# A change to a kernel

A Trainium2 kernel in raw Bass. Each change is traced through the code before it is run; then its result is given, and at the end why.

## The inputs

From the reference program:

~~~python
D_MODEL = 1024
BATCH = 1
SEQ = 256
DEPTH = 2
CHUNK = 64
N_A_LAYERS = DEPTH // 2
N_B_LAYERS = DEPTH - N_A_LAYERS
MIX_WIDTH = D_MODEL
MEM_TOKENS = 256
MEM_HEADS = 4
MEM_WIDTH = D_MODEL // 4
MEM_HEAD_DIM = MEM_WIDTH // MEM_HEADS
A_WIDTH = MIX_WIDTH - MEM_WIDTH
A_HEADS = 4
A_HEAD_DIM = A_WIDTH // A_HEADS
A_CONV = 4
B_HEAD_DIM = 64
B_HEADS = A_WIDTH // B_HEAD_DIM
B_WIDTH = B_HEADS * B_HEAD_DIM
BAND_CHUNKS = 9
BAND = BAND_CHUNKS * CHUNK
KV_PAD = BAND - CHUNK
MAX_REL = 128
REL_SIZE = MAX_REL + CHUNK
D_FF = ((8 * D_MODEL // 3 + 127) // 128) * 128
FFN_CONV = 3
A_IN = 4 * A_WIDTH + 2 * A_HEADS + MEM_WIDTH
B_IN = B_WIDTH + MEM_WIDTH
EPS = 1e-6
GRID_W = 64
CTX_LEN = 256
NA_HEADS = 8
NA_HEAD_DIM = 64
NA_WIDTH = NA_HEADS * NA_HEAD_DIM
NA_KH = 8
NA_KW = 16
HG_HEADS = 4
HG_KEY_DIM = 128
HG_VAL_DIM = 128
HG_KEY = HG_HEADS * HG_KEY_DIM
HG_VAL = HG_HEADS * HG_VAL_DIM
HG_CHUNK = 32
D_FF_2 = 2816
CONV_W = 3
N_EVEN = (DEPTH + 1) // 2
N_ODD = DEPTH // 2
def setup_inputs(seed=0):
    out = dict(first_inputs(seed))
    for name, value in second_inputs(seed + 1).items():
        if name != "x":
            out[name + "_2"] = value
    return out
def setup_inputs(seed=0):
    import zlib
    import numpy as np
    out = dict(_drawn_inputs(seed))
    spreads = {}
    factors = {'a_conv_b': 6.293,
     'ffn_conv_b': 3.687,
     'norm_mix_w_2': 4.556,
     'norm_ffn_w_2': 5.873,
     'na_rpb_2': 8.0,
     'hg_lb_logits_2': 8.0,
     'hg_norm_w_2': 8.0,
     'od_conv_b_2': 64.0,
     'ffn_conv_b_2': 8.0,
     'final_norm_w_2': 8.228}
    for name, (base, spread) in spreads.items():
        noise = np.random.default_rng([zlib.crc32(name.encode()), seed]).standard_normal(out[name].shape)
        drawn = base * np.exp(spread * noise) if base else spread * noise
        out[name] = __import__('jax').numpy.asarray(drawn.astype(out[name].dtype))
    for name, factor in factors.items():
        out[name] = (out[name] * factor).astype(out[name].dtype)
    return out
~~~

## The kernel

This version passes the check below. Parts that the changes do not touch are left out, as marked.

~~~python
import concourse.bass as bass
from concourse import mybir
from contextlib import ExitStack
FP = mybir.dt.float32
FR = mybir.dt.float32r
U32 = mybir.dt.uint32
ACT = mybir.ActivationFunctionType
ALU = mybir.AluOpType
AXX = mybir.AxisListType.X
P = 128
D = 1024
KB = D // P
T = 256
# ... lines 14 to 54 left out
        self.unit, self.kind, self.half, self.src = unit, kind, half, src
        self.number, self.banked = number, banked
def plan():
    jobs, unit, number, banked, last, ada, seen, split = {}, 0, 0, 0, [], {}, 0, [0]
# ... lines 59 to 71 left out
        jobs[name] = out
# ... lines 73 to 78 left out
JOBS, NU, LAST, ADA, SPLIT = plan()
# ... lines 80 to 111 left out
def build(nc, io, out):
    JN = JOBS
    with ExitStack() as ctx:
        def sb(name, shape, dt=FP):
            return ctx.enter_context(nc.sbuf_tensor(name, shape, dt))
# ... lines 117 to 123 left out
        h_hi = sb("h_hi", [P, KB, 512], FR)
        h_lo = sb("h_lo", [P, KB, 512], FR)
        mix_hi = sb("mix_hi", [P, KB, T], FR)
        mix_lo = sb("mix_lo", [P, KB, T], FR)
        hd_hi = sb("hd_hi", [P, 2, T], FR)
        hd_lo = sb("hd_lo", [P, 2, T], FR)
        vec = sb("vec", [P, NVEC])
        con = sb("con", [P, NCON])
        ones = sb("ones", [P, P])
        gw = sb("gw", [P, KB, 8])
        lb = sb("lb", [P, 4, 2, HGH])
# ... lines 135 to 140 stand in the diff
        arena = sb("arena", [P, arena_floats])
        def area(at, *shape):
            n = 1
            for s in shape:
                n *= s
            assert at + n <= arena_floats, (at, n)
            a = arena[:, at:at + n]
            if len(shape) == 1:
                return a
            if len(shape) == 2:
                return a.rearrange("p (a b) -> p a b", b=shape[1])
            return a.rearrange("p (a b c) -> p a b c", b=shape[1], c=shape[2])
# ... lines 153 to 180 left out
        g_tm = area(12416, 2, 8)
        g_col = area(12432, 2, 4)
        m_sel = area(12440, 4, P)
# ... lines 184 to 189 stand in the diff
        bqm = area(6656, 2, T)
        band = area(7168, BH, 384)
        ctxx = area(0, KB, T)
# ... lines 193 to 214 left out
        def vc(name, c=0, n=1):
            at = VECS[name][0] + c
            return vec[:, at:at + n]
# ... lines 218 to 225 left out
        Dn = [psum(f"D{i}") for i in range(4)]
# ... lines 227 to 241 left out
        T_B = memory_tiles(1, bqm, (b_p, b_t), "b_qm") + \
# ... lines 243 to 251 left out
        WIDE = ([Dn[0], Dn[1], L[1]], [Dn[2], Dn[3]], [N0[:, 0:T], L[0][:, 0:T]])
        ld = {n: sem(f"ld_{n}") for n in ("x", "mem", "vec", "con", "gate", "ctx", "band", "nbias", "hcons")}
# ... lines 254 to 256 left out
        job_done, job_evac = sem("job_done"), sem("job_evac")
        out_done = sem("out_done")
# ... lines 259 to 265 stand in the diff
            "at_sc", "at_max", "at_exp", "at_nrm", "at_tp", "at_pt", "at_o", "bias_ready", "hgf_sig", "hgq_silu",
# ... lines 267 to 273 stand in the diff
        def evacuated(name):
            j = JOBS[name][0]
            return j.banked
        def stored(name):
            return JOBS[name][-1].banked + 1
        def used(v):
            return raw_used[v % RING], v // RING + 1
        def finished(name):
            return JOBS[name][-1].number + 1
        block = ctx.enter_context(nc.Block())
        @block.sync
        def _(sp):
# ... lines 286 to 296 left out
            for k in range(KB):
                sp.wait_ge(R["t_done"], KB * N_FINAL + k + 1)
# ... lines 299 to 301 left out
        def _(gp):
            def windows(ap, pattern):
                return bass.AP(tensor=ap.tensor, offset=ap.offset, ap=pattern)
            nc.gpsimd.memset(ones[:], 1.0).then_inc(R["ones_set"], 1)
# ... lines 306 to 311 left out
            gp.wait_ge(R["rs_done"], 3)
# ... lines 313 to 320 left out
            gp.wait_ge(R["h_lo_done"], KB * 7)
            gp.dma_start(t[:].rearrange("p k n -> p (k n)")[:, 0:1536], io["hcons"]).then_inc(ld["hcons"], 16)
            gp.wait_ge(R["mix_lo_done"], MIX["hg"])
            gp.dma_start(nbias, io["nax"]).then_inc(ld["nbias"], 16)
        @block.scalar
        def _(act):
            A = nc.scalar
            made, stats, applied, copied = [0], [0], [0], [0]
            def hi(v):
# ... lines 330 to 332 left out
                A.activation(whi[v % RING][:], raw[v % RING][:], ACT.Copy).then_inc(unit_hi, 1)
            def rows_out():
                name, j = MODS[copied[0]]
                act.wait_ge(*used(j.unit))
                if copied[0]:
                    act.wait_ge(R["ada_turned"], copied[0])
                A.activation(ada_row[:], m_rows, ACT.Copy).then_inc(R["ada_out"], 1)
                copied[0] += 1
            def upto(v):
                while made[0] <= min(v, NU - 1):
                    if made[0] not in ADA_UNITS:
                        hi(made[0])
                    made[0] += 1
            def jobs(name, after=None):
                for n, j in enumerate(JOBS[name]):
                    upto(j.unit + 2)
                    if after:
                        act.wait_ge(job_evac, j.banked + 1)
                        after(n, j)
            def square(src, i):
                A.activation(sq[:, 2 * i:2 * i + 2, :], src[:, 2 * i:2 * i + 2, :], ACT.Square) \
                    .then_inc(R["sq_done"], 1)
            def root():
                stats[0] += 1
                act.wait_ge(R["rv_done"], stats[0])
                A.activation(rs[:], var[:], ACT.Sqrt).then_inc(R["rs_done"], 1)
            def stat(src, ready):
                for i in range(4):
                    act.wait_ge(*ready(i))
                    square(src, i)
                root()
            def apply(shift=None, col=0, before=None):
                base = KB * applied[0]
                applied[0] += 1
                if before:
                    act.wait_ge(job_done, before)
                for k in range(KB):
                    act.wait_ge(R["t_done"], base + k + 1)
                    dst = h_hi[:, k, col:col + T]
                    if shift is None:
                        A.activation(dst, t[:, k, :], ACT.Copy).then_inc(R["h_hi_done"], 1)
                    else:
# ... lines 375 to 380 stand in the diff
                for i in range(n + 5):
                    if i < n:
# ... lines 383 to 386 left out
                        A.activation(a["p"][g % 3][:, 0:a["w"]], SB_[g % len(SB_)][:, 0:a["w"]], ACT.Exp,
# ... lines 388 to 407 left out
                    if kind == 1 and j in after:
                        act.wait_ge(job_evac, j.banked + 1)
                        after[j]()
            def ffn(name, f, func):
                j0, u0, b0 = JOBS[name][0].number, JOBS[name][0].unit, JOBS[name][0].banked
                def wh(r, i):
                    s = (u0 + r) % RING
                    act.wait_ge(raw_full[s], i * 16 + 16 * ((u0 + r) // RING + 1))
                    act.wait_ge(job_done, i * 3 + (j0 + r - RING + 1))
                    A.activation(whi[s][:], raw[s][:], ACT.Copy).then_inc(unit_hi, 1)
                def gate(i):
                    act.wait_ge(job_evac, i * 2 + (b0 + 1))
                    A.activation(f_s, f_y, func).then_inc(R["ffn_act"], 1)
                def hidden(i, down):
                    act.wait_ge(job_evac, i * 2 + (b0 + 2))
                    if down is not None:
                        act.wait_ge(job_done, down)
                    A.activation(hd_hi[:], f_h, ACT.Copy).then_inc(R["hdh_done"], 1)
                upto(u0 + 2)
                gate(0)
                upto(u0 + 3)
                hidden(0, None)
                upto(u0 + 4)
                gate(1)
                upto(u0 + 5)
                upto(u0 + 6)
                hidden(1, j0 + 5)
                with act.Fori(2, NI - 1) as i:
                    wh(1, i)
                    gate(i)
                    wh(2, i)
                    wh(3, i)
                    hidden(i, i * 3 + (j0 + 2))
                made[0] = u0 + 3 * (NI - 1) + 1
                i = NI - 1
                upto(u0 + 3 * i + 1)
                gate(i)
                upto(u0 + 3 * i + 2)
                upto(u0 + 3 * i + 3)
                hidden(i, i * 3 + (j0 + 2))
                upto(u0 + 3 * i + 4)
# ... lines 449 to 454 left out
            A.activation(h_hi[:, :, T:512], t[:], ACT.Copy).then_inc(R["ctx_hi"], 1)
# ... lines 456 to 460 left out
            A.activation(sc[:].rearrange("p k n -> p (k n)"), vc("cc", 0, 16), ACT.Silu).then_inc(R["cc_ready"], 1)
# ... lines 462 to 465 left out
            def q_silu(n, j):
                dst = (aq if n < 3 else ak)[:, 2 * (n % 3):2 * (n % 3) + 2, :]
                A.activation(dst, m_y[n % 2], ACT.Silu).then_inc(R["q_silu"], 1)
            def o_sig(n, j):
                dst = ao[:, 2 * n:2 * n + 2, :]
                A.activation(dst, dst, ACT.Sigmoid).then_inc(R["o_sig"], 1)
# ... lines 472 to 474 left out
            A.activation(g_row[0:4, 2, :], g_row[0:4, 2, :], ACT.Exp).then_inc(R["gate_e"], 1)
            act.wait_ge(R["gate_e"], 1)
            A.activation(g_row[0:4, 2, :], g_row[0:4, 2, :], ACT.Ln, bias=1.0).then_inc(R["gate_l"], 1)
            jobs("a_qk", lambda n, j: q_silu(n + 2, j))
            act.wait_ge(R["row_ready"], 1)
            A.activation(g_row[0:4, 5, :], g_row[0:4, 5, :], ACT.Exp, scale=-1.0).then_inc(R["em_exp"], 1)
            def output_gate(n):
                j = JOBS["a_o"][n]
                act.wait_ge(job_evac, j.banked + 1)
# ... lines 484 to 486 left out
            for h in range(MH + 1):
                if h < MH:
# ... lines 489 to 491 left out
                    A.activation(m_e, m_arg, ACT.Exp).then_inc(R["ml_e"], 1)
# ... lines 493 to 495 left out
                if h:
# ... lines 497 to 500 left out
                    A.activation(m_sq[:, 0, :], Dn[2][:, 0:T], ACT.Square).then_inc(R["ml_sq"], 1)
# ... lines 502 to 509 left out
            upto(JOBS["mv1"][0].unit)
            act.wait_ge(R["ml_rv"], MH)
            A.activation(m_v, m_v, ACT.Sqrt).then_inc(R["ml_rs"], 1)
            for i in range(2):
                act.wait_ge(R["ml_h"], 4 * i + 4)
                A.activation(mix_hi[:, 3 * i:3 * i + 3, :], m_hm[:, 3 * i:3 * i + 3, :], ACT.Copy) \
# ... lines 516 to 542 stand in the diff
            def silu(a):
                A.activation(a, a, ACT.Silu).then_inc(R["hgq_silu"], 1)
            def of(name, half=0):
                act.wait_ge(job_evac, JOBS[name][half].banked + 1)
# ... lines 547 to 551 left out
            A.activation(lb[:, 0:2], lb[:, 0:2], ACT.Exp).then_inc(R["lb_exp"], 1)
            for e in range(2 * HGH + 2):
                s = e % 2
                if e < 2 * HGH:
                    act.wait_ge(R["hg_fg"], e + 1)
                    A.activation(s_b[s], s_fg[s], ACT.Ln).then_inc(R["hg_g"], 1)
                if 0 < e <= 2 * HGH:
# ... lines 559 to 561 left out
                    A.activation(s_kt.rearrange("p a b -> p (a b)"), Dn[1][:], ACT.Copy).then_inc(R["hg_kdt"], 1)
                    rows_out()
                if e < 2 * HGH:
# ... lines 565 to 567 left out
                    A.activation(s_q[s], s_b[s][:, 0:T], ACT.Exp).then_inc(R["hg_e"], 1)
                    A.activation(s_k[s], s_b[s][:, 0:T], ACT.Exp, scale=-1.0).then_inc(R["hg_e"], 1)
                    ends = s_b[s][:, CH - 1:T:CH] if s == 0 else s_b[s][:, 0:T:CH]
                    A.activation(s_dec[s][:], ends, ACT.Exp).then_inc(R["hg_e"], 1)
                    act.wait_ge(R["hg_bd"], e + 1)
                    A.activation(s_bd[s], s_bd[s], ACT.Exp).then_inc(R["hg_e"], 1)
# ... lines 574 to 595 left out
                if e >= 2 and e % 2 == 0:
                    h = e // 2 - 1
                    act.wait_ge(R["hg_o"], e)
                    A.activation(hf[1][:, h, 0:T], N0[:, 0:T], ACT.Copy).then_inc(R["hg_sq"], 1)
                    A.activation(hf[0][:, h, 0:T], N0[:, 0:T], ACT.Square).then_inc(R["hg_sq"], 1)
                if e >= 3 and e % 2 == 1:
                    h = (e - 3) // 2
                    act.wait_ge(R["hg_rv"], h + 1)
                    A.activation(rs[:], var[:], ACT.Sqrt).then_inc(R["hg_rs"], 1)
# ... lines 605 to 618 left out
            def o_round(n, j):
                if n % 2:
                    act.wait_ge(R["od_h"], n // 2 + 1)
                    A.activation(mix_hi[:, n - 1:n + 1, :], ocv, ACT.Copy).then_inc(R["mix_hi_done"], 1)
# ... lines 623 to 629 left out
        def _(dve):
            V = nc.vector
            steps, made, stats, applied, rounded = [0], [0], [0], [0], [0]
            def step(ins):
                ins.then_inc(dve_step, 1)
                steps[0] = steps[0] + 1
            def sync():
                dve.wait_ge(dve_step, steps[0])
# ... lines 638 to 641 left out
            def upto(v):
                while made[0] <= min(v, NU - 1):
                    if made[0] not in ADA_UNITS:
                        lo(made[0])
                    made[0] += 1
            def bank(j):
                return L[j.banked % 2]
            def jobs(name, evac, after={}):
                for n, j in enumerate(JOBS[name]):
                    upto(j.unit + 2)
                    dve.wait_ge(job_done, j.number + 1)
                    evac(n, j, bank(j)).then_inc(job_evac, 1)
                    if n in after:
                        after[n]()
            def pair(ap):
                return ap.rearrange("p (a b) -> p a b", b=T)
            def stat(dim=D):
                dve.wait_ge(R["ss_done"], stats[0] + 1)
                stats[0] += 1
                step(V.tensor_scalar(var[:], N0[:, 0:T], 1.0 / dim, EPS, ALU.mult, ALU.add))
                sync()
                V.reciprocal(var[:], var[:]).then_inc(R["rv_done"], 1)
            def apply(g, src=None, dst=None, shift=None, col=0, before=None, to_h=True):
                src = x if src is None else src
                dst = t if dst is None else dst
                dve.wait_ge(R["rs_done"], stats[0])
                if before:
                    dve.wait_ge(job_done, before)
                for k in range(KB + 1):
                    if k < KB:
                        V.scalar_tensor_tensor(dst[:, k, :], src[:, k, :], g(k), rs[:], ALU.mult, ALU.mult) \
                            .then_inc(R["t_done"], 1)
                    if to_h and k:
                        q = k - 1
                        dve.wait_ge(R["h_hi_done"], rounded[0] + q + 1)
                        a, b = h_lo[:, q, col:col + T], h_hi[:, q, col:col + T].bitcast(FP)
                        if shift is None:
                            V.tensor_tensor(a, t[:, q, :], b, ALU.subtract).then_inc(R["h_lo_done"], 1)
                        else:
                            V.scalar_tensor_tensor(a, t[:, q, :], shift(q), b, ALU.add, ALU.subtract) \
                                .then_inc(R["h_lo_done"], 1)
# ... lines 683 to 688 stand in the diff
                        if n == 0:
                            ins = V.tensor_scalar(y[:, c, :], src[:, c, :], w(c), bias(c), ALU.mult, ALU.add)
                        else:
                            a, b = (0, T - o) if o > 0 else (-o, T)
                            d = y[:, c, o:T] if o > 0 else y[:, c, 0:T + o]
                            ins = V.scalar_tensor_tensor(d, src[:, c, a:b], w(c), d, ALU.mult, ALU.add)
                        if n == len(taps) - 1 and c == 1:
                            return ins
                        step(ins)
                    sync()
            def attention(tl, t0, g0, mixbase, banks, beside={}, evac=None, after={}):
                n = len(tl)
                SB_, PT_, OB = banks
                for i in range(n + 4):
# ... lines 703 to 714 left out
                    if i >= 4 and (i - 4) % 4 == 3:
# ... lines 716 to 718 left out
                        V.tensor_tensor(mix_lo[:, m, :], OB[(g0 + gg) % 2], mix_hi[:, m, :].bitcast(FP),
                                        ALU.subtract).then_inc(R["mix_lo_done"], 1)
                    kind, j = beside.get(i - 1, (None, None))
                    if kind == 0:
                        upto(j.unit + 2)
                    elif kind == 1:
                        dve.wait_ge(job_done, j.number + 1)
# ... lines 726 to 732 stand in the diff
                        return V.tensor_tensor(dst, dst, pair(b[:]), ALU.add)
# ... lines 734 to 741 stand in the diff
                def wl(r, i):
                    s = (u0 + r) % RING
                    dve.wait_ge(unit_hi, i * 3 + (SPLIT[u0] + r + 1))
                    V.tensor_tensor(wlo[s][:], raw[s][:], whi[s][:].bitcast(FP), ALU.subtract).then_inc(raw_used[s], 1)
                def tap(i, n):
                    def col(c):
                        o = i * 8 + (at + 4 * c + n)
                        return vec[:, o:o + 1] if isinstance(i, int) else vec[:, bass.ds(o, 1)]
# ... lines 750 to 757 stand in the diff
                    V.tensor_tensor(f_h, f_s, pair(u_bank[:]), ALU.mult).then_inc(job_evac, 1)
                def hidden(i):
# ... lines 760 to 765 stand in the diff
                hidden(0)
                upto(u0 + 4)
                convolve(1, j0 + 2)
                upto(u0 + 5)
                multiply(1, j0 + 3)
# ... lines 771 to 777 stand in the diff
                    convolve(i, i * 3 + (j0 - 1))
                    wl(2, i)
# ... lines 780 to 782 left out
                steps[0] = n0 + per * (NI - 3)
# ... lines 784 to 792 left out
                for n in range(4):
                    if n < 3:
                        dve.wait_ge(R["down_done"], 3 * f + n + 1)
                    else:
# ... lines 797 to 803 stand in the diff
                            ins = V.scalar_tensor_tensor(dst, Dn[n][:, c * T:c * T + T], gate(2 * n + c), dst,
                                                         ALU.mult, ALU.add)
                            if c:
# ... lines 807 to 812 stand in the diff
                .then_inc(R["ctx_lo"], 1)
            upto(1)
# ... lines 815 to 817 left out
            stat()
            apply(lambda k: vc("mix_g", k))
            jobs("mv0", to_mkv(0, 1))
            def qk_conv(n, j, b):
                if n >= 2:
                    dve.wait_ge(R["q_silu"], n - 1)
# ... lines 824 to 886 left out
            def numerator(h):
# ... lines 888 to 890 left out
                dve.wait_ge(R["o_sig"], min(h + 1, 3))
# ... lines 892 to 930 left out
            upto(JOBS["mv1"][0].unit)
            for i in range(2):
                b3 = slice(3 * i, 3 * i + 3)
                dve.wait_ge(R["ml_h"], 4 * i + 4)
                dve.wait_ge(R["mix_hi_done"], MIX["memA"] + i + 1)
                V.tensor_tensor(mix_lo[:, b3, :], m_hm[:, b3, :], mix_hi[:, b3, :].bitcast(FP), ALU.subtract) \
# ... lines 937 to 957 stand in the diff
                V.memset(band[64:128, :, P + 192:P + 256], NEG).then_inc(R["bias_ready"], 1)
            stores = {}
            for n in range(3):
                if n:
                    stores[JOBS[f"kv_k{n}"][0]] = store_k(n)
                stores[JOBS[f"kv_v{n}"][0]] = store_v(n)
# ... lines 964 to 973 stand in the diff
                step(V.tensor_tensor(mod[:, layer, :, :], m_cols[:, 48 * layer:48 * layer + 48, :], bias, ALU.add))
                sync()
                for n, (slot, blk, c, name, at) in enumerate(gains):
                    ins = V.scalar_tensor_tensor(gain[:, slot, :], mod[:, layer, blk:blk + KB, c], 1.0,
                                                 vc(name, at, KB), ALU.add, ALU.mult)
                    if n == len(gains) - 1:
                        ins.then_inc(R["mod_ready"], 1)
                    else:
                        step(ins)
                dve.wait_ge(R["mod_ready"], layer + 1)
# ... lines 984 to 989 left out
            dve.wait_ge(R["h_lo_done"], rounded[0])
# ... lines 991 to 999 left out
            V.tensor_tensor(lb[:, 1], lg[:, 1], lb[:, 2], ALU.subtract).then_inc(R["lb_in"], 1)
# ... lines 1001 to 1014 left out
            def values(h):
                if h == 2:
                    dve.wait_ge(job_evac, JOBS["e_hi1"][0].banked + 1)
# ... lines 1018 to 1021 left out
            def forget(e):
                h, d = e // 2, e % 2
                dve.wait_ge(R["hgf_sig"], 4 * (h // 2) + 2 * d + h % 2 + 1)
                V.tensor_scalar(s_fg[d], hf[d][:, h, :], lb[:, 3, d, h:h + 1], lb[:, 2, d, h:h + 1],
                                ALU.mult, ALU.add).then_inc(R["hg_fg"], 1)
# ... lines 1027 to 1032 left out
            def decays(e):
                d = e % 2
                dve.wait_ge(R["hg_g"], e + 1)
                order = (lambda ap: ap[:, ::-1]) if d else (lambda ap: ap)
# ... lines 1037 to 1138 left out
            def short_conv(n):
                dve.wait_ge(job_evac, JOBS["o_cu"][2 * n + 1].banked + 1)
                at = VECS["od_conv"][0] + 8 * n
                if n:
                    dve.wait_ge(R["mix_lo_done"], MIX["na"] + n)
# ... lines 1144 to 1147 left out
                dve.wait_ge(R["mix_hi_done"], MIX["na"] + n + 1)
                V.tensor_tensor(mix_lo[:, 2 * n:2 * n + 2, :], ocv, mix_hi[:, 2 * n:2 * n + 2, :].bitcast(FP),
                                ALU.subtract).then_inc(R["mix_lo_done"], 1)
            for n, j in enumerate(JOBS["o_cu"]):
                upto(j.unit + 2)
                dve.wait_ge(job_done, j.number + 1)
                c_or_u(n, j, bank(j)).then_inc(job_evac, 1)
                dve.wait_ge(job_evac, j.banked + 1)
# ... lines 1156 to 1161 left out
            stat()
            apply(lambda k: vc("fin_w2", k), to_h=False)
        @block.tensor
        def _(pe):
            mm = nc.tensor.matmul
            stats, h_in = [0], [0]
            def mm3(dst, w, h, start, stop):
# ... lines 1169 to 1175 stand in the diff
                c0, cw = {"lat": (0, T), "lat2": (T, T), "mix": (0, T), "ctx": (T, T), "both": (0, 512)}[j.src]
                if 0 in parts:
                    pe.wait_ge(*used(j.unit))
                    if j.banked >= 2:
                        pe.wait_ge(job_evac, j.banked - 1)
                b = L[j.banked % 2]
                halves = (0,) if j.kind == "fm2" else parts
                def product(part, k, start, stop):
                    if j.kind in ("fm", "ffn"):
                        dst = b[:, part * T:part * T + T]
                        W = [q[:, k, part * P:part * P + P] for q in w]
                        H = [q[:, k, c0:c0 + cw] for q in rows]
                    elif j.kind == "fm2":
                        dst = b[:]
                        W = [q[:, k, j.half * P:j.half * P + P] for q in w]
                        H = [q[:, k, :] for q in rows]
                    else:
                        dst = b[:, part * 256:part * 256 + 256]
                        at = (c0 if j.kind == "tm" else j.half * T) + part * P
                        W = [q[:, k, at:at + P] for q in rows]
                        H = [q[:, k, :] for q in w]
                    return mm3(dst, W, H, start, stop)
                if first:
                    for n, k in enumerate(order):
                        if h_base is not None:
                            pe.wait_ge(R["h_lo_done"], h_base + k + 1)
                        if mixed is not None:
# ... lines 1203 to 1217 stand in the diff
                        after[n]()
            def turn(n):
                pe.wait_ge(R["ada_out"], n + 1)
                for c in range(2):
                    ins = mm(m_cols[:, 2 * n + c, :], ada_row[:, c * P:c * P + P], cn("fold"), start=True, stop=True)
                ins.then_inc(R["ada_turned"], 1)
            def modulate(n, first=False):
# ... lines 1225 to 1234 left out
            def sums(i):
                pe.wait_ge(R["sq_done"], 4 * stats[0] + i + 1)
                for k in (2 * i, 2 * i + 1):
                    ins = mm(N0[:, 0:T], ones[:, 0:P], sq[:, k, :], start=k == 0, stop=k == KB - 1)
                if i == 3:
                    ins.then_inc(R["ss_done"], 1)
                    stats[0] += 1
# ... lines 1242 to 1253 stand in the diff
                wide = banks is WIDE
                for i in range(n + 3):
                    if i < n:
# ... lines 1257 to 1259 left out
                        if a["needs"]:
                            pe.wait_ge(job_evac, stored(a["needs"]))
# ... lines 1262 to 1284 left out
                    if i >= 3:
# ... lines 1286 to 1291 left out
                        dst = OB[(g0 + gg) % 2][pr:pr + 64, c:c + P]
                        for kb, v in enumerate(a["v"]):
# ... lines 1294 to 1300 stand in the diff
                    s = (u0 + r) % RING
                    pe.wait_ge(raw_used[s], i + ((u0 + r) // RING + 1))
                    pe.wait_ge(job_evac, i * 2 + (b0 + which - 1))
                    b = L[(b0 + which) % 2]
                    w = [q[s][:].rearrange("p (k n) -> p k n", n=256) for q in (whi, wlo)]
                    for part in range(2):
# ... lines 1307 to 1322 left out
                def last_down():
# ... lines 1324 to 1327 left out
                    for c in range(KB):
                        for kt in range(2):
                            ins = mm3(Dn[c // 2][:, (c % 2) * T:(c % 2) * T + T],
                                      [q[:, kt, c * P:c * P + P] for q in w],
                                      [q[:, kt, :] for q in (hd_hi, hd_lo)], False, kt == 1)
# ... lines 1333 to 1339 stand in the diff
                down(1, 1, first=True)
                with pe.Fori(2, NI - 1) as i:
# ... lines 1342 to 1344 left out
                i = NI - 1
                chunk(-1, i, 0)
# ... lines 1347 to 1353 stand in the diff
            stat()
            jobs("mv0")
            def gate_products():
                pe.wait_ge(ld["gate"], 16)
                for tb in range(2):
                    for k in range(KB):
                        ins = mm(M0[:, 8 * tb:8 * tb + 8], t[:, k, tb * P:tb * P + P], gw[:, k, :],
# ... lines 1361 to 1396 left out
            pe.wait_ge(R["q_silu"], 6)
            pe.wait_ge(R["cc_ready"], 1)
            pe.wait_ge(R["rows_clear"], 1)
            pe.wait_ge(R["mix_lo_done"], MIX["memA"])
            scores(0)
            job(JOBS["a_o"][1])
            for h in range(MH):
# ... lines 1404 to 1412 left out
                weighted(Dn[3][:, 0:T], lambda s: ones[:, 0:P]).then_inc(R["ml_num"], 1)
                if h < 2:
                    job(JOBS["a_o"][2], parts=(h,))
                pe.wait_ge(R["ml_sq"], 2 * h + 2)
                mm(N0[:, 0:T], ones[:, 0:P], m_sq[:, 0, :], start=True, stop=False)
                mm(N0[:, 0:T], ones[hp, 0:P], m_sq[hp, 1, :], start=False, stop=True).then_inc(R["ml_ss"], 1)
                modulate(2 * h, h == 0)
                modulate(2 * h + 1)
# ... lines 1421 to 1434 stand in the diff
            pe.wait_ge(R["mod_ready"], 1)
            jobs("e_ff0", fresh=True)
# ... lines 1437 to 1439 left out
            pe.wait_ge(job_evac, stored("e_hi0"))
            def head_sums(h):
                pe.wait_ge(R["hg_sq"], 2 * h + 2)
                mm(N0[:, T:512], ones[:, 0:P], hf[0][:, h, 0:T], start=True, stop=True).then_inc(R["hg_ss"], 1)
            for e in range(2 * HGH):
# ... lines 1445 to 1459 left out
                if e == 4:
                    pe.wait_ge(job_evac, stored("e_hi1"))
# ... lines 1462 to 1487 left out
            pe.wait_ge(R["mix_lo_done"], MIX["hg"])
            pe.wait_ge(job_evac, evacuated("e_out"))
# ... lines 1490 to 1497 left out
def kernel(**inputs):
# ... lines 1499 to 1502 left out
    def rows(m):
        return np.ascontiguousarray(m.T.reshape(KB, P, -1).transpose(1, 0, 2))
# ... lines 1505 to 1547 left out
    parts = {
# ... lines 1549 to 1582 left out
    row, col = (1 - i // 64)[:, None, None] + np.arange(6)[None, :, None], (63 - c[:, None, None]) + cc[None]
# ... lines 1584 to 1600 left out
~~~

## The check

Each version is built for the chip and then run in the instruction-level simulator with its race detector on. The run must end, and the outputs must be finite and agree with the reference within bounds. A version can fail by a data race, a semaphore race, a deadlock, NaN or inf, wrong values, a read of memory that it has not written, or a refusal by the build. The simulator fills memory that was never written with NaN and refuses most reads of bytes that still belong to an earlier tile.

## Change 1, to the kernel above

~~~diff
--- before.py
+++ after.py
@@ -135,6 +135,7 @@
         rs = sb("rs", [P, T])
         var = sb("var", [P, T])
         sc = sb("sc", [P, KB, 2])
+        rs_col = sb("rs_col", [P, 2])
         mod = sb("mod", [P, 2, 48, 2])
         gain = sb("gain", [P, 5, KB])
         arena_floats = 14848
@@ -184,6 +185,7 @@
         f_y = area(8704, 2, T)
         f_s = area(9216, 2, T)
         f_h = area(9728, 2, T)
+        f_g = area(10240, 2, T)
         bk = area(2048, 6, T)
         bv = area(3584, 2, 768)
         bq = area(5120, 6, T)
@@ -259,7 +261,7 @@
         dve_step, act_step = sem("dve_step"), sem("act_step")
         R = {n: sem(n) for n in (
             "ones_set", "cc_ready", "rows_clear", "ada_out", "ada_turned", "ctx_hi", "ctx_lo", "sq_done", "ss_done", "rv_done", "rs_done", "t_done",
-            "h_hi_done", "h_lo_done", "x_ready", "mod_ready", "q_silu", "o_sig",
+            "h_hi_done", "h_lo_done", "rs_turn", "x_ready", "mod_ready", "q_silu", "o_sig",
             "gate_tm", "gate_sum", "gate_T", "gate_in", "gate_e", "gate_l", "row_ready", "em_exp", "em_ready",
             "acol_T", "acol_ready", "ml_s", "ml_arg", "ml_e", "ml_mask", "ml_p", "ml_num", "ml_sq", "ml_ss",
             "ml_post", "ml_rv", "ml_rs", "ml_h", "mix_hi_done", "mix_lo_done", "ffn_act", "hdh_done", "hdl_done", "down_done",
@@ -267,7 +269,7 @@
             "lb_in", "lb_exp", "hg_fg", "hg_g", "hg_b", "hg_bd", "hg_e", "hg_kd", "hg_vb", "hg_att", "hg_kdt",
             "hg_am", "hg_u", "hg_st", "hg_o", "hg_sq", "hg_ss", "hg_rv", "hg_rs", "hg_h", "od_h")}
         MIX = {"memA": 2, "ml": 4, "memB": 6, "B": 12, "hg": 16, "na": 20, "od": 24}
-        N_FINAL = 11
+        N_FINAL = 7
         def pieces(h):
             b = 3 * (h // 2)
             return (b, b + 1, 0) if h % 2 == 0 else (b + 2, b + 1, 64)
@@ -375,6 +377,10 @@
                         A.activation(dst, t[:, k, :], ACT.Identity, bias=shift(k)).then_inc(R["h_hi_done"], 1)
             def ffn_parts(n):
                 return lambda i: (R["x_ready"], 4 * n + i + 1)
+            def rows_hi(g, i, col=0):
+                for c in (2 * i, 2 * i + 1):
+                    A.activation(h_hi[:, c, col:col + T], x[:, c, :], ACT.Identity, scale=g(c)) \
+                        .then_inc(R["h_hi_done"], 1)
             def attention(tl, t0, g0, banks, beside={}, after={}):
                 n = len(tl)
                 SB_, PT_, OB = banks
@@ -516,27 +522,38 @@
                     .then_inc(R["mix_hi_done"], 1)
             jobs("mk1")
             jobs("mv1")
-            jobs("a_out", lambda n, j: square(x, n))
+            def a_rows(n, j):
+                square(x, n)
+                rows_hi(lambda k: vc("ffn_g", k), n)
+            jobs("a_out", a_rows)
+            upto(JOBS["ffn0"][2].unit)
             root()
-            apply()
             ffn("ffn0", 0, ACT.Silu)
-            stat(x, ffn_parts(0))
-            apply(before=finished("ffn0"))
-            apply(col=T)
+            for i in range(4):
+                act.wait_ge(R["x_ready"], i + 1)
+                square(x, i)
+                rows_hi(lambda k: vc("kv_g", k), i)
+            for i in range(4):
+                rows_hi(lambda k: vc("mix_g", KB + k), i, T)
+            upto(JOBS["kv_v0"][0].unit)
+            root()
             jobs("kv_k0")
             jobs("b_qm")
             attention(T_B, len(T_A), 2, NARROW, BESIDE_B)
             upto(JOBS["b_out"][0].unit + 1)
-            jobs("b_out", lambda n, j: square(x, n))
+            def b_rows(n, j):
+                square(x, n)
+                rows_hi(lambda k: vc("ffn_g", KB + k), n)
+            jobs("b_out", b_rows)
+            upto(JOBS["ffn1"][2].unit)
             root()
-            apply()
             ffn("ffn1", 1, ACT.Silu)
             stat(x, ffn_parts(1))
             applied[0] += 1
             stat(ctxx, lambda i: (ld["ctx"], 16))
             act.wait_ge(R["mod_ready"], 1)
             apply(lambda k: mod[:, 0, k, 1:2], T)
-            stat(x, lambda i: (R["t_done"], KB * 5 + 2 * i + 2))
+            stat(x, lambda i: (R["t_done"], KB * 1 + 2 * i + 2))
             apply(lambda k: mod[:, 0, k, 0:1])
             def f_sig(d, h):
                 A.activation(hf[d][:, h, :], hf[d][:, h, :], ACT.Sigmoid).then_inc(R["hgf_sig"], 1)
@@ -683,6 +700,15 @@
                 applied[0] += 1
                 if to_h:
                     rounded[0] += KB
+            def rows_lo(g, i, col=0):
+                for c in (2 * i, 2 * i + 1):
+                    dve.wait_ge(R["h_hi_done"], rounded[0] + c + 1)
+                    V.scalar_tensor_tensor(h_lo[:, c, col:col + T], x[:, c, :], g(c), h_hi[:, c, col:col + T].bitcast(FP),
+                                           ALU.mult, ALU.subtract).then_inc(R["h_lo_done"], 1)
+                if i == 3:
+                    rounded[0] += KB
+            def over_rows(ap):
+                return ap.unsqueeze(1).to_broadcast([P, 2, T])
             def conv(y, src, taps, bias, offsets):
                 for n, (w, o) in enumerate(zip(taps, offsets)):
                     for c in range(2):
@@ -726,7 +752,10 @@
                         evac[j](bank(j)).then_inc(job_evac, 1)
                     if i in after:
                         after[i]()
-            def residual(name, gate=None):
+            def residual(name, gate=None, g=None):
+                def rows(n):
+                    dve.wait_ge(job_evac, JOBS[name][n].banked + 1)
+                    rows_lo(g, n)
                 def evac(n, j, b):
                     if gate is None:
                         dst = x[:, 2 * n:2 * n + 2, :]
@@ -734,8 +763,10 @@
                     d = [x[:, 2 * n + c, :] for c in range(2)]
                     step(V.scalar_tensor_tensor(d[0], b[:, 0:T], gate(2 * n), d[0], ALU.mult, ALU.add))
                     return V.scalar_tensor_tensor(d[1], b[:, T:512], gate(2 * n + 1), d[1], ALU.mult, ALU.add)
-                jobs(name, evac)
-            def ffn(name, f, offsets, gate=None):
+                jobs(name, evac, {} if g is None else {n: (lambda n=n: rows(n - 1)) for n in range(1, 4)})
+                if g is not None:
+                    rows(3)
+            def ffn(name, f, offsets, gate=None, scaled=True, g=None):
                 j0, u0, b0 = JOBS[name][0].number, JOBS[name][0].unit, JOBS[name][0].banked
                 at = VECS["ffn_conv"][0] + 8 * NI * f
                 g_bank, u_bank = L[b0 % 2], L[(b0 + 1) % 2]
@@ -750,8 +781,13 @@
                     return col
                 def convolve(i, g_job):
                     dve.wait_ge(job_done, g_job + 1)
-                    conv(f_y, pair(g_bank[:]), [tap(i, n) for n in range(3)], tap(i, 3), offsets) \
-                        .then_inc(job_evac, 1)
+                    if scaled:
+                        conv(f_y, pair(g_bank[:]), [tap(i, n) for n in range(3)], tap(i, 3), offsets) \
+                            .then_inc(job_evac, 1)
+                    else:
+                        step(V.tensor_tensor(f_g, pair(g_bank[:]), over_rows(rs[:]), ALU.mult))
+                        sync()
+                        conv(f_y, f_g, [tap(i, n) for n in range(3)], tap(i, 3), offsets).then_inc(job_evac, 1)
                 def multiply(i, u_job):
                     dve.wait_ge(job_done, u_job + 1)
                     dve.wait_ge(R["ffn_act"], i + (f * NI + 1))
@@ -760,6 +796,9 @@
                     dve.wait_ge(R["hdh_done"], i + (f * NI + 1))
                     V.tensor_tensor(hd_lo[:], f_h, hd_hi[:].bitcast(FP), ALU.subtract).then_inc(R["hdl_done"], 1)
                 upto(u0 + 2)
+                if not scaled:
+                    stat()
+                    dve.wait_ge(R["rs_done"], stats[0])
                 convolve(0, j0)
                 upto(u0 + 3)
                 multiply(0, j0 + 1)
@@ -771,7 +810,7 @@
                 upto(u0 + 6)
                 hidden(1)
                 n0 = steps[0]
-                per = 5
+                per = 5 if scaled else 6
                 with dve.Fori(2, NI - 1) as i:
                     steps[0] = (i - 2) * per + n0
                     wl(1, i)
@@ -797,7 +836,13 @@
                         dve.wait_ge(job_done, finished(name))
                     if gate is None:
                         dst = x[:, 2 * n:2 * n + 2, :]
-                        V.tensor_tensor(dst, dst, pair(Dn[n][:]), ALU.add).then_inc(R["x_ready"], 1)
+                        part = f_y if n % 2 else f_g
+                        step(V.tensor_tensor(part, pair(Dn[n][:]), over_rows(rs[:]), ALU.mult))
+                        sync()
+                        V.tensor_tensor(dst, dst, part, ALU.add).then_inc(R["x_ready"], 1)
+                        if g is not None and n:
+                            dve.wait_ge(R["x_ready"], 4 * f + n)
+                            rows_lo(g, n - 1)
                     else:
                         for c in range(2):
                             dst = x[:, 2 * n + c, :]
@@ -807,6 +852,9 @@
                                 ins.then_inc(R["x_ready"], 1)
                             else:
                                 step(ins)
+                if g is not None:
+                    dve.wait_ge(R["x_ready"], 4 * f + 4)
+                    rows_lo(g, 3)
             CAUSAL3, CENTRED3 = (0, 1, 2), (0, 1, -1)
             dve.wait_ge(R["ctx_hi"], 1)
             V.tensor_tensor(h_lo[:, :, T:512], t[:], h_hi[:, :, T:512].bitcast(FP), ALU.subtract) \
@@ -937,21 +985,28 @@
                     .then_inc(R["mix_lo_done"], 1)
             jobs("mk1", to_mkv(1, 0))
             jobs("mv1", to_mkv(1, 1))
-            residual("a_out")
+            residual("a_out", g=lambda k: vc("ffn_g", k))
+            ffn("ffn0", 0, CAUSAL3, scaled=False, g=lambda k: vc("kv_g", k))
+            for i in range(4):
+                rows_lo(lambda k: vc("mix_g", KB + k), i, T)
+            upto(JOBS["kv_v0"][0].unit)
             stat()
-            apply(lambda k: vc("ffn_g", k))
-            ffn("ffn0", 0, CAUSAL3)
-            stat()
-            apply(lambda k: vc("kv_g", k), before=finished("ffn0"))
-            apply(lambda k: vc("mix_g", KB + k), col=T)
+            dve.wait_ge(R["rs_done"], stats[0])
             def store_k(n):
-                return lambda b: V.tensor_copy(bk[:, 2 * n:2 * n + 2, :], pair(b[:]))
+                return lambda b: V.tensor_tensor(bk[:, 2 * n:2 * n + 2, :], pair(b[:]), over_rows(rs[:]), ALU.mult)
             def store_v(n):
-                return lambda b: V.tensor_copy(bv[:, :, 256 * n:256 * n + 256], pair(b[:]))
+                def run(b):
+                    step(V.tensor_scalar(bv[:, 0, 256 * n:256 * n + 256], b[:, 0:T], rs_col[:, 0:1], None, ALU.mult))
+                    return V.tensor_scalar(bv[:, 1, 256 * n:256 * n + 256], b[:, T:512], rs_col[:, 1:2], None, ALU.mult)
+                return run
             def store_q(n):
-                return lambda b: V.tensor_scalar(bq[:, 2 * n:2 * n + 2, :], pair(b[:]), 0.125, None, ALU.mult)
+                return lambda b: V.scalar_tensor_tensor(bq[:, 2 * n:2 * n + 2, :], pair(b[:]), 0.125, over_rows(rs[:]),
+                                                        ALU.mult, ALU.mult)
             jobs("kv_k0", lambda n, j, b: store_k(0)(b))
-            jobs("b_qm", lambda n, j, b: V.tensor_scalar(bqm, pair(b[:]), 0.125, None, ALU.mult))
+            jobs("b_qm", lambda n, j, b: V.scalar_tensor_tensor(bqm, pair(b[:]), 0.125, over_rows(rs[:]), ALU.mult, ALU.mult))
+            dve.wait_ge(R["rs_turn"], 1)
+            step(V.tensor_copy(rs_col[:], Dn[2][:, 0:2]))
+            sync()
             def mask_band():
                 dve.wait_ge(ld["band"], 16 * 2 * BH)
                 V.memset(band[64:128, :, 64:128], NEG).then_inc(R["bias_ready"], 1)
@@ -964,10 +1019,8 @@
                 stores[JOBS[f"b_q{n}"][0]] = store_q(n)
             attention(T_B, len(T_A), 2, MIX["ml"], NARROW, BESIDE_B, stores, {5: mask_band})
             upto(JOBS["b_out"][0].unit + 1)
-            residual("b_out")
-            stat()
-            apply(lambda k: vc("ffn_g", KB + k))
-            ffn("ffn1", 1, CAUSAL3)
+            residual("b_out", g=lambda k: vc("ffn_g", KB + k))
+            ffn("ffn1", 1, CAUSAL3, scaled=False)
             def modulation(layer, gains):
                 dve.wait_ge(R["ada_turned"], 24 * (layer + 1))
                 bias = vc("ada_b", 48 * layer, 48).unsqueeze(2).to_broadcast([P, 48, 2])
@@ -1169,7 +1222,7 @@
                 for n, (a, b) in enumerate(((0, 0), (0, 1), (1, 0))):
                     ins = mm(dst, w[a], h[b], start=start and n == 0, stop=stop and n == 2, skip_group_check=True)
                 return ins
-            def job(j, first=False, h_base=None, mixed=None, parts=(0, 1), order=range(KB)):
+            def job(j, first=False, h_base=None, mixed=None, parts=(0, 1), order=range(KB), mid=None):
                 s = j.unit % RING
                 w = [r[s][:].rearrange("p (k n) -> p k n", n=256) for r in (whi, wlo)]
                 rows = (mix_hi, mix_lo) if j.src == "mix" else (h_hi, h_lo)
@@ -1203,15 +1256,17 @@
                             pe.wait_ge(R["mix_lo_done"], mixed(k))
                         for part in halves:
                             ins = product(part, k, n == 0 and part == 0, n == KB - 1)
+                        if mid and n == 5:
+                            mid()
                 else:
                     for part in halves:
                         for k in range(KB):
                             ins = product(part, k, k == 0, k == KB - 1)
                 if 1 in parts:
                     ins.then_inc(job_done, 1)
-            def jobs(name, fresh=False, after={}, mixed=None, order=range(KB)):
+            def jobs(name, fresh=False, after={}, mixed=None, order=range(KB), mid=None):
                 for n, j in enumerate(JOBS[name]):
-                    job(j, n == 0 and (fresh or mixed is not None), h_in[0] if fresh else None, mixed, order=order)
+                    job(j, n == 0 and (fresh or mixed is not None), h_in[0] if fresh else None, mixed, order=order, mid=mid)
                     if n == 0 and fresh:
                         h_in[0] += KB
                     if n in after:
@@ -1242,12 +1297,15 @@
             def stat():
                 for i in range(4):
                     sums(i)
-            def residual(name, mixed, order=range(KB)):
+            def last_sums():
+                sums(2)
+                sums(3)
+            def residual(name, mixed, order=range(KB), late=False):
                 if name == "e_out":
                     pe.wait_ge(R["mix_lo_done"], MIX["na"])
                 jobs(name, after={1: lambda: sums(0), 2: lambda: sums(1)}, mixed=mixed, order=order)
-                sums(2)
-                sums(3)
+                if not late:
+                    last_sums()
             def attention(tl, t0, g0, mixbase, banks, beside={}, after={}):
                 n = len(tl)
                 SB_, PT_, OB = banks
@@ -1294,7 +1352,7 @@
                             ins = mm(dst, v, a["t"][g % 2][:, kb * P:kb * P + P], start=kb == 0,
                                      stop=kb == len(a["v"]) - 1)
                         ins.then_inc(R["at_o"], 1)
-            def ffn(name, f):
+            def ffn(name, f, mid=None, sums_behind=True):
                 jl = JOBS[name]
                 j0, u0, b0 = jl[0].number, jl[0].unit, jl[0].banked
                 def chunk(r, i, which):
@@ -1333,7 +1391,7 @@
                         if c % 2 and c < KB - 1:
                             ins.then_inc(R["down_done"], 1)
                     ins.then_inc(job_done, 1)
-                job(jl[0], True, h_in[0])
+                job(jl[0], True, h_in[0], mid=mid)
                 h_in[0] += KB
                 for j in jl[1:4]:
                     job(j)
@@ -1347,7 +1405,8 @@
                 chunk(0, i, 1)
                 down(1, i)
                 last_down()
-                stat()
+                if sums_behind:
+                    stat()
             pe.wait_ge(R["ctx_lo"], 1)
             jobs("mk0")
             pe.wait_ge(R["ones_set"], 1)
@@ -1421,14 +1480,18 @@
             turn(7)
             jobs("mk1")
             jobs("mv1")
-            residual("a_out", lambda k: MIX["memA"] + (k // 3 + 1 if k < 6 else 0), [6, 7, 0, 1, 2, 3, 4, 5])
-            ffn("ffn0", 0)
-            jobs("kv_k0", fresh=True)
+            residual("a_out", lambda k: MIX["memA"] + (k // 3 + 1 if k < 6 else 0), [6, 7, 0, 1, 2, 3, 4, 5], late=True)
+            ffn("ffn0", 0, last_sums, sums_behind=False)
+            jobs("kv_k0", fresh=True, mid=stat)
             jobs("b_qm", fresh=True)
+            pe.wait_ge(R["rs_done"], stats[0])
+            for tb in range(2):
+                ins = mm(Dn[2][:, tb:tb + 1], rs[0:1, tb * P:tb * P + P], ones[0:1, 0:1], start=True, stop=True)
+            ins.then_inc(R["rs_turn"], 1)
             attention(T_B, len(T_A), 2, MIX["ml"], NARROW, BESIDE_B)
             turn(23)
-            residual("b_out", lambda k: MIX["memB"] + (k + 1 if k < 6 else 0), [6, 7, 0, 1, 2, 3, 4, 5])
-            ffn("ffn1", 1)
+            residual("b_out", lambda k: MIX["memB"] + (k + 1 if k < 6 else 0), [6, 7, 0, 1, 2, 3, 4, 5], late=True)
+            ffn("ffn1", 1, last_sums)
             stat()
             stat()
             h_in[0] += KB
~~~

### Trace

1. The hunks in order.
 - Tiles: adds `rs_col` [P,2] and `f_g` at arena floats 10240 to 10752.
 - Semaphores: adds `rs_turn`; `N_FINAL` goes 11 to 7.
 - ACT helper: adds `rows_hi`, which writes `h_hi` from `x` scaled by g.
 - ACT main: four `apply` calls become `rows_hi`, with `upto` before `root`; an absolute `t_done` base goes from KB*5 to KB*1.
 - DVE helpers: adds `rows_lo` and `over_rows`.
 - DVE `residual` gains interleaved `rows`.
 - DVE `ffn` scales the gate bank by `rs` into `f_g`, has `per` 6, and scales the down result.
 - DVE main: `store_k/v/q` and `bqm` scale by `rs` or `rs_col`; `rs_col` is copied from `Dn[2]`.
 - PE: adds a `mid` callback, late sums, the turn of `rs` into `Dn[2]`, and `sums_behind`.

2. Algebra. `rs` is one value per token, identical on every partition because `ones` sums over all of them. Products are linear in h per token, so W(x·g)·rs = W(x·g·rs). The gate passes a convolution across tokens with a bias, and `f_g` is scaled before `conv`. The up branch stays unscaled: `f_h = f_s * u`. The down result is per token, and `part = Dn[n] * rs` restores the factor. K, Q and `bqm` are feature-major, with tokens on the free axis, so `over_rows(rs[:])` fits. V has tokens on partitions: `at = ... + part * P` puts block tb in columns tb*256, and `rs_col[:, 0:1]` and `[:, 1:2]` match.

3. The split: hi = round(x·g) by ACT, lo = `x * g - h_hi`. The ScalarE scale may be a per-partition pointer. Values are sound at relative precision even without normalisation.

4. Does the `a_out` interleave deadlock? DVE n=0: evac, `job_evac`. n=1: evac, then `rows(0)` waits for `h_hi_done` 8·r+1 and +2. ACT issues those in `a_rows(0)` once `job_evac` reaches banked+1, which was raised at n=0. ACT's `upto(j.unit + 2)` comes before that and depends on older jobs. Of the evacuations, PE job 2 needs only that of job 0. At n=3 `rows(2)` follows, then `rows(3)`. Every link points backwards, so no cycle.

5. PE then runs `job(jl[0], True, h_in[0], mid=mid)`. At n=5, rows 0 to 5 are awaited, then `sums(2)` and `sums(3)` wait for `sq_done`; ACT puts `square(x, n)` before `rows_hi` n. DVE needs unit u0+2 first, and ACT runs `upto(JOBS["ffn0"][2].unit)` before `root`. If ACT reached `root` first, DVE's `upto(u0 + 2)` would block `stat`; the added line prevents it. The ring wait for that unit could at most name an early ffn job, and none of those needs `rs` before the first bank is evacuated. `kv_v0` has the same arrangement: `upto` on both engines before `root` and `stat`.

6. Writes to `h_hi`/`h_lo` against earlier PE reads. For `a_out` row n, ACT has `job_evac` of that job, hence its `job_done`; matmuls complete in program order by the Trainium skill's tensor-engine page, so older users of columns 0:T are finished. For the kv rows ACT waits for `x_ready` i+1, whose add followed `down_done` from `last_down`, issued after the last `chunk`. Thus dropping `before=finished("ffn0")` loses nothing. Columns T:512 were last read by jobs before `a_out`. The `b_out` rows follow all kv and q jobs.

7. DVE in ffn. `f_g` is written by `step`, then `sync()`, then read by `conv`. Its next write at i+1 comes after `multiply(i)` waited for `ffn_act`, which ACT raises after the `job_evac` of that conv. Steps per trip: three taps of two channels less the returned one is 5, plus the scaling 1, giving 6. At i=2 the base is n0, at i=3 n0+6, and after the loop n0+6·(NI−3). `per = 5 if scaled else 6` agrees.

8. The down residual. n=0 uses `f_g`, n=1 `f_y`, n=2 `f_g`, n=3 `f_y`. Each mult is synced before its add. Does n=2 overwrite `f_g` under the add of n=0? In ffn0 a wait on `x_ready` 1 stands between. In ffn1 there is no `g`, but n=1's `sync()` waits for a later Vector instruction than that add. The Trainium skill describes VectorE as a strict FIFO whose next op does not start before the pipe empties, with an exception for ops that are not held; here a completion wait on a later op lies between. `f_y`'s last ACT reader was awaited by `ffn_act`. In ffn0, `rows_lo(n-1)` reads x only after `x_ready` n; the last reads after `x_ready` 4.

9. Does `f_g` overlap live data? It lies inside `band`, 7168 to 7168+12·384 = 11776. What must survive ffn0 into attention B cannot lie there. `gp.wait_ge(R["rs_done"], 3)` still names the third root: mix, ffn0, kv. That root needs `rv_done` from the DVE `stat` issued after ffn0's last use of `f_g`. The lines behind that wait are left out. In ffn1 the band has been consumed by the attention before.

10. `rs` and `var` reuse. Each root follows `rv_done`, which DVE raises after its own reads of the old `rs`; every DVE `stat` is preceded by a wait for the previous `rs_done`. PE's read of `rs[0:1, ...]` comes before the sums of `b_out`, so the next `ss_done`, `rv_done` and root are behind it. `sq` is rewritten for kv only after ffn0's `ss_done` chain.

11. The turn: K=1, M=128, N=1, fp32, output `Dn[2][:, tb:tb+1]`. The second `start=True` clears bits, not data, by the skill's PSUM page, so column 0 survives. Who last used `Dn[2]`? DVE read it in the ffn0 residual, and PE waits for `rs_done` after that. Who writes it next? `attention` with `NARROW`, whose definition is left out. If `Dn[2]` holds transposes, the first write needs softmax results that come after DVE's copy in program order; if it held scores, it could meet the copy. `WIDE` puts `Dn[2]` in its second, transpose list. This remains the unseen item.

12. `N0`: kv sums run inside `kv_k0`, and DVE's `stat` reads them before its attention work. The earlier reader is ordered by `rv_done`, root and the new squares. The late sums of `a_out` and `b_out` stay one group in `N0` while other banks receive products.

13. Counts. Four applies vanish from `t_done`: ffn0, kv, mix T, ffn1. So 11−4 = 7 and 5−4 = 1. `h_hi_done` and `h_lo_done` still gain 8 per set, so gp's `KB * 7` holds. Does the new `step` in `store_v` disturb a count? `steps[0]` advances in plain Python there, and the in-order `job_evac` on its second half covers the first.

14. Legality: each new Vector instruction has at most one PSUM input; `rs` and `rs_col` are in SBUF from partition 0. The broadcast resembles `.unsqueeze(2).to_broadcast(...)` in `modulation`. `rs_col` adds 8 bytes per partition and `f_g` stays below 14848. `rs_col` is written and synced before the first `store_v` in attention.

15. Weighing: nothing printed fails. The riskiest new access is DVE's read of `Dn[2][:, 0:2]` against the attention's reuse of that bank. `dve.wait_ge(R["rs_turn"], 1)` closes its write side, and DVE's program order closes its release if the bank takes transposes. Were that false, a data race would come first. The forecast is a pass.

Verdict before the run: it passes the check (chance of passing: 82 in 100).

### Result

The version passed the check. It also gave the right result on a Trainium2 chip.

## Why change 1 passed

A near version deadlocked:

~~~text
DeadlockException: Deadlock detected!
simulate(): machine quiescent with 9 timeline(s) still parked — deadlock:
  Core 0: ACT waits for DVE, DVE waits for ACT.
  The program has branches, so an instruction said to be still to come may never run.
  Core 0: ACT is stuck at I-397 (Activation, kernel.py:360): rv_done (Sem130) is 1 and must be >= 2. DVE I-2059 (Reciprocal, kernel.py:677) would add 1, but comes 2 instructions after I-2055, where DVE is stuck; 9 more instructions would add to it.
[cut]
~~~

From that version to this one:

~~~diff
--- before.py
+++ after.py
@@ -527,4 +527,5 @@
                 rows_hi(lambda k: vc("ffn_g", k), n)
             jobs("a_out", a_rows)
+            upto(JOBS["ffn0"][2].unit)
             root()
             ffn("ffn0", 0, ACT.Silu)
@@ -535,4 +536,5 @@
             for i in range(4):
                 rows_hi(lambda k: vc("mix_g", KB + k), i, T)
+            upto(JOBS["kv_v0"][0].unit)
             root()
             jobs("kv_k0")
@@ -544,4 +546,5 @@
                 rows_hi(lambda k: vc("ffn_g", KB + k), n)
             jobs("b_out", b_rows)
+            upto(JOBS["ffn1"][2].unit)
             root()
             ffn("ffn1", 1, ACT.Silu)
~~~

The place closest to breaking is the join before each `root()`. `root()` makes ACT wait for `rv_done`. In the new `ffn` with `scaled=False`, DVE runs `upto(u0 + 2)` before `stat()`, the only place that raises it there. The low half of a unit needs ACT's high half of the same unit, as `dve.wait_ge(unit_hi, ...)` in `wl` shows; the body of `lo` is left out. ACT's `jobs` reaches only `j.unit + 2` of the last `a_out` job, likely one unit short.

The line `upto(JOBS["ffn0"][2].unit)` makes ACT produce that unit before it parks. `upto(JOBS["kv_v0"][0].unit)` and `upto(JOBS["ffn1"][2].unit)` do the same at the later joins.

The near version lacks all three. Its message shows ACT parked with `rv_done` at 1, needing 2. The mix root took the first, so this is the ffn0 root. DVE is stuck at I-2055, before its Reciprocal I-2059, likely on `unit_hi`; the message gives the cycle but not that semaphore. Failures at the kv and ffn1 joins were not run.

The deciding rule comes from the code: an engine must not wait for a result that its peer computes only after work this engine has yet to issue.

The trace in hindsight. The forecast was right. Step 5 decided it: it named the cycle that the near version then showed, "If ACT reached `root` first, DVE's `upto(u0 + 2)` would block `stat`", and the line that prevents it. The recounts hold: 5 and 6 steps per trip, `N_FINAL` 7, the `t_done` base KB*1, and the third root for gp. Step 5's ring wait rested on left-out lines, as did step 9 on data inside `band` and step 11 on `NARROW`. The pass shows no race reported on `Dn[2]` or `f_g`, and the correct chip run agrees. Step 15 ranked the `Dn[2]` read as riskiest, though the near version broke at the join of step 5.

To carry over. When a statistic moves behind weight preparation on one engine, list what that engine prepares before producing the statistic, and check that the engine waiting for it has already issued every half those preparations need.
